# A change to a kernel

A Trainium2 kernel in raw Bass. Each change is traced through the code before it is run; then its result is given, and at the end why.

## The inputs

From the reference program:

~~~python
D_MODEL = 1024
BATCH = 1
SEQ = 128
DEPTH = 2
DEC_BATCH = 1
DEC_SEQ = 2048
PAST_LEN = 256
GRID_W = 64
N_MIXERS = 2
N_ATTN_LAYERS = (DEPTH + 1) // 2
N_MLSTM_LAYERS = DEPTH // 2
HEAD_DIM = 64
N_HEADS = D_MODEL // HEAD_DIM
N_KV_HEADS = N_HEADS // 4
GROUP = N_HEADS // N_KV_HEADS
WINDOW = 128
QBLK = 128
KWIN = QBLK + 2 * WINDOW
ROPE_BASE = 10000.0
ATTN_Q_DIM = N_HEADS * HEAD_DIM
ATTN_KV_DIM = N_KV_HEADS * HEAD_DIM
ATTN_IN_DIM = 2 * ATTN_Q_DIM + 2 * ATTN_KV_DIM
M_HEADS = 8
M_HD = D_MODEL // M_HEADS
M_DIM = M_HEADS * M_HD
M_CHUNK = 64
M_IN_DIM = 5 * M_DIM + 4 * M_HEADS
EPS = 1e-6
kernel_name = 'hybrid_dit_swa_mlstm_step'
_drawn_inputs = setup_inputs
def setup_inputs(seed: int = 0) -> dict:
    key = jax.random.key(seed)
    ks = jax.random.split(key, 24)
    def nrm(k, shape, s):
        return s * jax.random.normal(k, shape, dtype=jnp.float32)
    D = D_MODEL
    i_bias = nrm(ks[19], (N_MLSTM_LAYERS, 2, M_HEADS), 0.1)
    f_bias = 3.0 + nrm(ks[20], (N_MLSTM_LAYERS, 2, M_HEADS), 0.5)
    b_gates = jnp.stack([i_bias[:, 0], f_bias[:, 0], i_bias[:, 1], f_bias[:, 1]], axis=1).reshape(N_MLSTM_LAYERS, 4 * M_HEADS)
    return {
        'x_prompt': nrm(ks[0], (BATCH, SEQ, D), 1.0),
        'x_sample': nrm(ks[1], (DEC_BATCH, DEC_SEQ, D), 1.0),
        'cache_k': nrm(ks[2], (DEC_BATCH, N_ATTN_LAYERS, PAST_LEN, N_KV_HEADS, HEAD_DIM), 1.0),
        'cache_v': nrm(ks[3], (DEC_BATCH, N_ATTN_LAYERS, PAST_LEN, N_KV_HEADS, HEAD_DIM), 1.0),
        'state_C': nrm(ks[4], (DEC_BATCH, N_MLSTM_LAYERS, 2, M_HEADS, M_HD, M_HD), 0.5),
        'state_n': nrm(ks[5], (DEC_BATCH, N_MLSTM_LAYERS, 2, M_HEADS, M_HD), 0.5),
        'state_m': nrm(ks[6], (DEC_BATCH, N_MLSTM_LAYERS, 2, M_HEADS), 0.5),
        'c': nrm(ks[7], (DEC_BATCH, D), 1.0),
        'c_ctx': nrm(ks[8], (D,), 1.0),
        'attn_norm_w': 1.0 + nrm(ks[9], (N_ATTN_LAYERS, D), 0.02),
        'attn_ada_w': nrm(ks[10], (N_ATTN_LAYERS, D, 3 * D), 0.5 * D ** -0.5),
        'attn_ada_b': nrm(ks[11], (N_ATTN_LAYERS, 3 * D), 0.02),
        'attn_w_in': nrm(ks[12], (N_ATTN_LAYERS, D, ATTN_IN_DIM), D ** -0.5),
        'attn_sink': nrm(ks[13], (N_ATTN_LAYERS, N_HEADS), 0.5),
        'attn_w_out': nrm(ks[14], (N_ATTN_LAYERS, ATTN_Q_DIM, D), ATTN_Q_DIM ** -0.5),
        'mlstm_norm_w': 1.0 + nrm(ks[15], (N_MLSTM_LAYERS, D), 0.02),
        'mlstm_ada_w': nrm(ks[16], (N_MLSTM_LAYERS, D, 3 * D), 0.5 * D ** -0.5),
        'mlstm_ada_b': nrm(ks[17], (N_MLSTM_LAYERS, 3 * D), 0.02),
        'mlstm_w_in': nrm(ks[18], (N_MLSTM_LAYERS, D, M_IN_DIM), D ** -0.5),
        'mlstm_b_gates': b_gates,
        'mlstm_w_out': nrm(ks[21], (N_MLSTM_LAYERS, M_DIM, D), M_DIM ** -0.5),
        'final_norm_w': 1.0 + nrm(ks[22], (D,), 0.02),
    }
def setup_inputs(seed=0):
    import zlib
    import numpy as np
    out = dict(_drawn_inputs(seed))
    spreads = {}
    factors = {'state_m': 11.548,
     'attn_norm_w': 2.898,
     'attn_sink': 64.0,
     'final_norm_w': 21.443,
     'cache_k': 8.0,
     'cache_v': 8.0,
     'state_C': 3.294,
     'state_n': 3.922}
    for name, (base, spread) in spreads.items():
        noise = np.random.default_rng([zlib.crc32(name.encode()), seed]).standard_normal(out[name].shape)
        drawn = base * np.exp(spread * noise) if base else spread * noise
        out[name] = __import__('jax').numpy.asarray(drawn.astype(out[name].dtype))
    for name, factor in factors.items():
        out[name] = (out[name] * factor).astype(out[name].dtype)
    return out
~~~

## The kernel

This version passes the check below. Parts that the changes do not touch are left out, as marked.

~~~python
import math
from contextlib import ExitStack
import concourse.bass as bass
from concourse import mybir
F32 = mybir.dt.float32
F32R = mybir.dt.float32r
BF16 = mybir.dt.bfloat16
ALU = mybir.AluOpType
ACT = mybir.ActivationFunctionType
AX = mybir.AxisListType
ds = bass.ds
P = 128
D = 1024
KT = D // P
SAMPLE = 2048
NS = SAMPLE // P
CTX = NS
NT = NS + 1
# ... lines 19 to 21 left out
NKV = 4
NHEAD = 16
MH = 8
# ... lines 25 to 28 left out
NG = len(GROUPS)
# ... lines 30 to 52 left out
def at(n):
    return n + 1
class Shelf:
    def __init__(self, nc, base):
        self.nc, self.at = nc, base
    def __call__(self, name, shape, dtype=F32):
        t = self.nc.alloc_sbuf_tensor_at(name, shape, dtype, offset=self.at)
        self.at += 32 * math.ceil(math.prod(shape[1:]) / 8)
# ... lines 61 to 63 left out
def first_stage(E, s_first_lo):
    nc = E.nc
    tiles_only, gate_take, columns, late = (Shelf(nc, E.attn_where + x) for x in (0, 18432, 22528, 32000))
    sem = lambda n: E.semaphore(n)
# ... lines 68 to 72 left out
    s_ck, s_ckt, s_ckc, s_cko = (sem(x) for x in ("ck_loaded", "ck_turned", "ck_copied", "ck_stored"))
    s_ada = [sem(f"ada_loaded{j}") for j in range(6)]
# ... lines 75 to 92 stand in the diff
    sel = columns("sel", [P, 2])
    rows = [E.arena[:, 7, j * 512:(j + 1) * 512] for j in range(2)]
    gate_rows = [gate_take("gate_rows_biased", [34, D])[:, :],
                 E.arena[0:34, :, :].rearrange("p a n -> p (a n)")[:, 5 * D + 512:6 * D + 512]]
    grow, gbias = [t[0:2, :] for t in gate_rows], [t[32:34, :] for t in gate_rows]
# ... lines 98 to 104 stand in the diff
    hbank = [E.bank[4:6], E.bank[6:8]]
    x_src = lambda n: E.a["x_prompt"][0] if n == CTX else E.x_tile(n)
    cond_of = lambda n: 1 if n == CTX else 0
    is_gate = lambda n: n % 6 >= 4
# ... lines 109 to 117 stand in the diff
        if used_by[n] is not None:
            sp.wait_ge(s_prod, used_by[n] + 1)
        sp.dma_start(ada[n], w[0].rearrange("(p k) m -> p k m", k=KT)[:, :, c * 512:(c + 1) * 512]).then_inc(s_ada[n % 6], 16)
    def load_bias(sp, layer):
# ... lines 122 to 128 stand in the diff
        load_chunk(sp, 4)
        for r in range(2):
            for k in range(2):
                sp.dma_start(ckr[:, k, :, r, :], E.a["cache_k"][0, 0, k * P:(k + 1) * P]).then_inc(s_ck, 16)
        for c0, src in attn_kv_columns(E, 0):
            sp.dma_start(raw[:, :, c0:c0 + HD], src).then_inc(s_raw, 16)
        load_chunk(sp, 5)
        load_chunk(sp, 6)
        load_chunk(sp, 7)
# ... lines 138 to 144 stand in the diff
        load_chunk(sp, 8)
    def sync_ropes(sp):
        sp.wait_ge(s_prod, 9)
    def sync_last(sp):
        sp.wait_ge(s_grow, 4)
# ... lines 150 to 152 left out
    def gpsimd(pool):
        E.count_from_one(pool)
        for n in range(NT):
            pool.wait_ge(s_ha, n + 1)
            pool.wait_ge(s_hd, n + 1)
            if n == CTX:
# ... lines 159 to 165 stand in the diff
    def scalar(act):
        with nc.allow_non_contiguous_dma(reason="short vectors"):
            act.dma_start(cnd[:, 0, :], E.a["c"].rearrange("a (p k) -> p (a k)", k=KT)).then_inc(s_cond, 16)
            act.dma_start(cnd[:, 1, :], E.a["c_ctx"].rearrange("(p k) -> p k", k=KT)).then_inc(s_cond, 16)
            act.dma_start(E.ident[:, :], E.a["ident"]).then_inc(s_ident, 16)
            act.dma_start(vecrows[0:8, :], E.a["attn_norm_w"].rearrange("a (k p) -> (a k) p", p=P)).then_inc(s_vecrows, 16)
            act.dma_start(vecrows[8:24, :], E.a["attn_ada_b"][:, 0:2 * D].rearrange("a (k p) -> (a k) p", p=P)).then_inc(s_vecrows, 16)
            act.dma_start(vecrows[24:32, :], E.a["mlstm_norm_w"].rearrange("a (k p) -> (a k) p", p=P)).then_inc(s_vecrows, 16)
            act.dma_start(vecrows[32:48, :], E.a["mlstm_ada_b"][:, 0:2 * D].rearrange("a (k p) -> (a k) p", p=P)).then_inc(s_vecrows, 16)
# ... lines 175 to 184 stand in the diff
            load(n)
        def copy_rows(n):
            act.wait_ge(s_prod, n + 1)
# ... lines 188 to 192 left out
        def cached_keys():
            for x in range(2):
                act.wait_ge(s_ckt, x + 1)
                ins = act.copy(ckt[:, :, x, :], E.bank[1 + 2 * x][:, :].rearrange("p (h t) -> p h t", h=NKV))
            ins.then_inc(s_ckc, 1)
        act.wait_ge(s_silu, 2)
        stats(0)
# ... lines 200 to 213 stand in the diff
            for k in range(4):
                last = act.activation(htmp[n % 2][:, k, :], hbank[n % 2][0][:, k * P:(k + 1) * P], ACT.Identity,
# ... lines 216 to 219 left out
            if n + 1 in CHUNK_BEHIND:
                copy_rows(CHUNK_BEHIND[n + 1])
# ... lines 222 to 224 left out
    def vector(dve):
# ... lines 226 to 229 left out
        dve.tensor_scalar(cnd_e[:, :, :], cnd_e[:, :, :], 1.0, None, ALU.add).then_inc(s_silu, 1)
# ... lines 231 to 233 left out
        dve.tensor_tensor(silu[:, :, 0:2].rearrange("p k c -> p c k"), cnd[:, :, :], cnd_e[:, :, :], ALU.mult).then_inc(s_silu, 1)
        dve.wait_ge(s_ident, 16)
        dve.tensor_reduce(sel[:, :], E.ident[:, :].rearrange("p (g r) -> p r g", g=4)[:, 0:2, :], AX.X, ALU.add).then_inc(s_sel, 1)
        def reciprocal(n):
            dve.wait_ge(s_std, n + 1)
            dve.reciprocal(rs[:, n:n + 1], std[:, n:n + 1]).then_inc(s_rs, 1)
# ... lines 240 to 247 stand in the diff
                if is_gate(n - 2):
# ... lines 249 to 252 left out
        def gate_row(n):
# ... lines 254 to 257 left out
            dve.tensor_tensor(grow[layer][:, cols], row_bank(n)[0:2, :], gbias[layer][:, cols], ALU.add).then_inc(s_grow, 1)
        def mods(layer):
            dve.wait_ge(s_turned, 4 * layer + 4)
            v0 = layer * 24
            for c in range(2):
                column = lambda b: modps[b].rearrange("p (k r) -> p k r", r=2)[:, :, c]
                dve.tensor_tensor(E.hshift[:, layer, c, :], column(0), vecs[:, v0 + 8:v0 + 16], ALU.add)
                ins = dve.tensor_tensor(E.hscale[:, layer, c, :], column(1), vecs[:, v0 + 16:v0 + 24], ALU.add)
# ... lines 266 to 271 left out
        def modulate(n):
            dve.wait_ge(s_tp, n + 1)
# ... lines 274 to 276 left out
            for k in range(4, KT):
                last = dve.tensor_scalar(htmp[n % 2][:, k, :], hbank[n % 2][1][:, (k - 4) * P:(k - 3) * P],
                                         E.hscale[:, 0, c, k:k + 1], E.hshift[:, 0, c, k:k + 1], ALU.mult, ALU.add)
# ... lines 280 to 295 left out
        for n in range(NT):
            modulate(n)
            if n >= 1:
# ... lines 299 to 308 stand in the diff
    def turn_of(pe, n):
        layer, c = n // 6, n % 6
        pe.wait_ge(s_row, n + 1)
        if is_gate(n):
            pe.matmul(row_bank(n)[0:2, :], sel[:, :], rows[n % 2][:, :], start=True, stop=True).then_inc(s_gsum, 1)
            return
        if layer == 1:
            pe.wait_ge(s_mod, 1)
        for b in range(4):
            at0 = ((c % 2) * 4 + b) * 2
            ins = pe.matmul(modps[c // 2][:, at0:at0 + 2], rows[n % 2][:, b * P:(b + 1) * P], sel[:, :],
                            start=True, stop=True)
        ins.then_inc(s_turned, 1)
    def chunk_of(pe, n):
        pe.wait_ge(s_ada[n % 6], 16 * (n // 6 + 1))
        if n >= 5:
            pe.wait_ge(s_row, n)
            if is_gate(n - 1):
                pe.wait_ge(s_grow, gate_no(n - 1) + 1)
        elif n >= 2:
            pe.wait_ge(s_row, n - 1)
        for k in range(KT):
            q = k % 4
            ins = pe.matmul(row_bank(n)[32 * q:32 * q + 32, :], silu[:, k, :], ada[n][:, k, :],
                            start=(k < 4), stop=(k >= 4))
        ins.then_inc(s_prod, 1)
    def tensor(pe, first_keys):
        chunk, turn = (lambda n: chunk_of(pe, n)), (lambda n: turn_of(pe, n))
        def transposes(n):
            pe.wait_ge(s_xn, n + 1)
            if n >= 2:
                pe.wait_ge(s_ha, n - 1)
# ... lines 341 to 347 stand in the diff
        pe.transpose(vecps[:, 0:48], vecrows, E.ident[0:48, 0:48]).then_inc(s_vec, 1)
# ... lines 349 to 361 left out
        for t in range(2, NT):
            transposes(t)
            if t - 1 in CHUNK_BEHIND:
                turn(CHUNK_BEHIND[t - 1])
            if t == 4:
                pe.wait_ge(s_ck, 64)
                pe.wait_ge(s_row, 4)
                for x in range(2):
                    for h in range(NKV):
# ... lines 371 to 377 stand in the diff
            if t in CHUNK_BEHIND:
                chunk(CHUNK_BEHIND[t])
# ... lines 380 to 385 stand in the diff
    def __init__(self, E, ctx, tag, blocks_per_iter, buffers=None):
        nc = E.nc
        self.E, self.B = E, blocks_per_iter
        sb = lambda n, s, d=F32: ctx.enter_context(nc.sbuf_tensor(f"{tag}_{n}", s, d))
        sem = lambda n: E.semaphore(f"{tag}_{n}")
# ... lines 391 to 413 left out
    def act_hi(self, act, n, loads):
        act.wait_ge(self.s_raw, at(loads * 16))
        for half in range(2):
            if half == 0:
                act.wait_ge(self.s_used, at(n))
            else:
                act.wait_ge(self.s_unit, at(n * NG))
            k = slice(4 * half, 4 * half + 4)
            act.copy(self.hi[:, k, :], self.raw[:, k, :]).then_inc(self.s_hi, 1)
# ... lines 423 to 431 left out
        E = self.E
# ... lines 433 to 445 left out
def attn_kv_columns(E, kv):
    w_in = E.a["attn_w_in"][0].rearrange("(k p) m -> p k m", p=P)
    return [(0, w_in[:, :, ds(kv * HD + 2 * D, HD)]), (HD, w_in[:, :, ds(kv * HD + (2 * D + NKV * HD), HD)])]
def phase_attn(E):
    nc = E.nc
    SWAP = [(p + 16) % 32 for p in range(32)]
    with ExitStack() as ctx:
        sem = lambda n: E.semaphore(n)
# ... lines 454 to 462 left out
        q_hi = split("q_hi", E.arena_at + 3 * 4 * D, SAMPLE)
# ... lines 464 to 469 stand in the diff
        k_hi = sb("k_hi", [P, KREQ], F32R)
        sink = sb("sink", [P, NHEAD])
# ... lines 472 to 477 left out
        J = Projection(E, ctx, "attn", 5, E.first_w)
# ... lines 479 to 481 left out
        (s_shuf, s_cos, s_rope, s_gth, s_release, s_kdup, s_vT, s_vS, s_kvo, s_kvst, s_ckl, s_cvl,
         s_const, s_sin) = (sem(x) for x in (
# ... lines 484 to 495 left out
        E.og_tile = lambda t, j: t[:, :, (NT - 1 - j) * P:(NT - j) * P]
# ... lines 497 to 500 left out
        E.w_order = (1, 2, 0, 3, 4, 5, 6, 7)
# ... lines 502 to 504 left out
        ROPES = 3 * NG
# ... lines 506 to 534 left out
        def keys_part(i):
            if i == NG:
                return slice(0, PAST)
            t0, wl, wc = lat_ctx(i)
            return slice(KLAT + t0, KLAT + t0 + wl)
# ... lines 540 to 552 left out
        E.count_from_one = count_from_one
        S = first_stage(E, J.s_lo)
# ... lines 555 to 563 stand in the diff
                    col = (0 if kinds[m] == "q" else D) + (m - 1) // 2 * P
                    J.sp_load(sp, kv * 5 + m, [(0, w_in[:, :, kv * 2 * P + col:kv * 2 * P + col + P])])
                def rotary(kv, m, g):
                    rope = NG * (0, 1, 0, 2)[m] + g
                    t0, wl, wc = lat_ctx(g)
                    b, rows = rope % 2, HD if m == 0 else P
                    sp.wait_ge(s_rope, at(kv * ROPES + (rope - 1 if rope >= 2 else 0)))
                    if g == 0 and m != 1:
                        sp.wait_ge(s_S, at(kv * (2 * NU) + (NU if m == 3 else 0)))
                    sp.dma_start(cs[b][0:rows, :, 0:wl], E.a["rotary"][0:rows, :, t0:t0 + wl]).then_inc(s_cs[b], 16)
                def recip_rows(kv, sub):
                    i = kv * 2 + sub
                    sp.wait_ge(s_rope, at(kv * ROPES + NG * (2 + sub)))
                    for r in range(QUADS):
# ... lines 578 to 582 left out
                        for hh in range(2):
                            sp.dma_start(shuf[HD * hh:HD * hh + HD, :], E.recip_dram[i, r, hh:hh + 1, :].partition_broadcast(HD)).then_inc(s_rb, 16)
                def store(kv, sub):
                    sp.wait_ge(s_scaled, at((kv * 2 + sub + 1) * QUADS))
                    sp.wait_ge(s_og, at(kv * (2 * NT) + (sub + 1) * NT))
                    done = E.s_kept if (kv, sub) == (NKV - 1, 1) else s_ogst
                    sp.dma_start(E.ogT_dram[kv * 2 + sub], gT[:, :]).then_inc(done, 16)
                load_weights(0, 1)
                S.load_chunk(sp, 9)
# ... lines 592 to 597 stand in the diff
                    if kv:
                        load_weights(kv, 1)
                    for g in range(2, NG):
                        rotary(kv, 0, g)
                    if kv == 0:
                        sp.wait_ge(S.s_gst, 16)
# ... lines 604 to 613 left out
                    if kv == 0:
                        S.sync_last(sp)
# ... lines 616 to 627 left out
                    if last:
                        sp.wait_ge(J.s_unit, at(NKV * 5 * NG))
                        sp.wait_ge(s_rope, at(NKV * ROPES))
# ... lines 631 to 637 left out
                        sp.wait_ge(s_S, at(NKV * (2 * NU)))
                        sp.dma_start(spare[:, 3:5, :], w_out[:, 3:5, :]).then_inc(s_wo, 16)
                        sp.wait_ge(s_pT, at(NKV * (2 * NU)))
                        sp.wait_ge(s_scaled, at(2 * NKV * QUADS))
# ... lines 642 to 649 left out
                sp.wait_ge(s_kvst, at(32 * NKV))
                sp.wait_ge(s_wo, at(48))
            @block.gpsimd
            def _(pool):
                S.gpsimd(pool)
                pool.sem_inc(J.s_hi, 2)
                def head(kv, last):
                    rope = 0
                    for m, kind in enumerate(kinds):
                        if kind == "g":
                            sub = m // 2 - 1
                            bbase = kv * (2 * NT) + sub * NT
                            def sink_less_max(b):
# ... lines 663 to 665 left out
                                pool.tensor_tensor(sarg[:, b % 2, :], negm[:, b % 2, :],
                                                   sink[:, kv * 4 + 2 * sub:kv * 4 + 2 * sub + 2], ALU.add).then_inc(s_sarg, 1)
                            def scale(r):
# ... lines 669 to 673 left out
                                pool.tensor_tensor(g, g, shuf, ALU.mult).then_inc(s_scaled, 1)
# ... lines 675 to 678 left out
                            for b in range(NT):
# ... lines 680 to 688 left out
                                if last and m == 4 and b in (9, 13):
                                    n = (b - 9) // 4
                                    pool.wait_ge(s_ogl, at(16 * (n + 1)))
                                    pool.wait_ge(s_scaled, at((2 * NKV - 1) * QUADS + 1))
# ... lines 693 to 699 left out
                        for g in range(NG):
                            t0, wl, wc = lat_ctx(g)
# ... lines 702 to 713 stand in the diff
            @block.scalar
            def _(act):
                copy_rows = S.scalar(act)
                act.wait_ge(s_ready, 1)
                copy_rows(9)
                S.load_chunk(act, 10)
                J.act_hi(act, 1, 3)
                for kv in range(NKV):
# ... lines 722 to 728 stand in the diff
                        if wc:
                            act.wait_ge(s_release, at(kv * (5 * NG) + NG))
                        ins = act.copy(kT[HD:P, KLAT + t0:KLAT + t0 + wl], kT[0:HD, KLAT + t0:KLAT + t0 + wl])
# ... lines 732 to 739 left out
                    if kv == 0:
                        act.wait_ge(S.s_gst, 16)
                    act.wait_ge(s_pv, at(kv * (2 * NT)))
                    for r, (a, z) in enumerate(VGROUPS):
# ... lines 744 to 749 left out
                            ins = act.copy(vS[:, VT_REQ:VT_REQ + 1, :], src[:, CTX - a:CTX - a + 1, :])
# ... lines 751 to 768 stand in the diff
                            act.wait_ge(s_sarg, at(bbase + b + 1))
# ... lines 770 to 780 left out
                        def exponential(b, hh):
# ... lines 782 to 785 left out
                            act.activation(x, x, ACT.Exp, bias=negm[:, b % 2, hh:hh + 1], scale=-1.0,
                                           accum_out=rsum[:, b % 2, hh:hh + 1]).then_inc(s_p, 1)
                        act.wait_ge(s_rope, at(kv * ROPES + NG * (2 + sub)))
# ... lines 789 to 802 left out
                        for s in range(2, NT + 2):
                            if last and s == CTX:
                                act.wait_ge(s_wo, at(16))
                                act.wait_ge(s_S, at(NKV * (2 * NU) - 2))
# ... lines 807 to 812 left out
                        if last:
                            act.wait_ge(s_S, at(NKV * (2 * NU)))
                            act.wait_ge(s_nm, at(NKV * (2 * NU)))
# ... lines 816 to 818 left out
            def _(dve):
                copy_rows, gate_row, mods = S.vector(dve)
                dve.wait_ge(s_ready, 1)
                def rope_unit(kv, rope, m, rows, dst, off, req, g):
                    t0, wl, wc = lat_ctx(g)
# ... lines 824 to 834 stand in the diff
                    ins.then_inc(s_cos, 1)
                    if wc:
                        ins = dve.tensor_copy(dst[0:rows, req:req + P], bank[0:rows, wl:wl + P])
                    return ins
                def head(kv, last):
                    rope = 0
                    dve.wait_ge(s_const, at(16))
                    dve.wait_ge(s_nm, at(kv * (2 * NU)))
                    dve.tensor_scalar(nsk, sink[:, kv * 4:kv * 4 + 4].rearrange("p (a b) -> p a b", a=2), -1.0, None, ALU.mult).then_inc(s_nk, 1)
                    for m, kind in enumerate(kinds):
# ... lines 845 to 847 left out
                        def softmax_max(w):
# ... lines 849 to 858 left out
                            dve.tensor_tensor_reduce(x, y, window(b),
                                                     scale=-(HD ** -0.5), scalar=nsk[:, sub, hh:hh + 1],
                                                     op0=ALU.add, op1=ALU.min,
                                                     accum_out=negm[:, b % 2, hh:hh + 1]).then_inc(s_nm, 1)
# ... lines 863 to 869 left out
                        def denominators(b):
# ... lines 871 to 873 left out
                            dve.tensor_tensor(den[:, p, :], rsum[:, p, :], esink[:, p, :], ALU.add).then_inc(s_den, 1)
# ... lines 875 to 881 left out
                        def gate(b):
# ... lines 883 to 888 left out
                            if b < LONE:
                                dve.scalar_tensor_tensor(g, weighted, 0.5, g, ALU.mult, ALU.mult).then_inc(s_og, 1)
                                return
                            dve.scalar_tensor_tensor(g, spread, 0.5, g, ALU.mult, ALU.mult).then_inc(s_gr, 1)
                            dve.wait_ge(s_gr, at((kv * 2 + sub) * (NT - LONE) + b - LONE + 1))
                            dve.tensor_tensor(g, weighted, g, ALU.mult).then_inc(s_og, 1)
# ... lines 895 to 902 left out
                        for g in range(NG):
# ... lines 904 to 908 left out
                            if kind == "kv":
# ... lines 910 to 915 left out
                                rope += 1
# ... lines 917 to 924 left out
                            elif kind == "q":
                                if g == 0 and m == 3:
                                    dve.wait_ge(s_S, at(kv * (2 * NU) + NU))
                                ins = rope_unit(kv, rope, m, P, qT, 0, CTX * P, g)
                                if lat_ctx(g)[2]:
                                    ins.then_inc(s_release, 1)
                                else:
                                    dve.wait_ge(s_cos, at(kv * ROPES + rope + 1))
                                    dve.sem_inc(s_release, 1)
                                rope += 1
# ... lines 935 to 943 stand in the diff
                                    if m == 2:
# ... lines 945 to 948 left out
                                if g == 0 and m == 2:
                                    dve.wait_ge(s_vT, at(kv * 4 + 4))
                                    dve.wait_ge(s_nk, at(kv + 1))
                                    if kv == 0:
                                        dve.wait_ge(S.s_gst, 32)
# ... lines 954 to 959 left out
                                dve.scalar_tensor_tensor(gT[:, tok], gth[g % 2][:, 0:w], 1.0, unit_bank(kv, m, g)[:, 0:w],
                                                         ALU.add, ALU.mult).then_inc(s_release, 1)
# ... lines 962 to 992 left out
            def _(pe):
                def unit(kv, m, g, k0=0, k1=KT):
                    sub = m // 2 - 1
                    if k0 > 0 or (kv, m) == (0, 0):
                        pass
                    elif (kv, m) == (0, 1):
                        if g == 2:
                            pe.wait_ge(S.s_mod, 2)
                        pe.wait_ge(s_release, at((1, 2, 3, NG, NG + 1)[g]))
                    elif kinds[m] == "g":
                        if g == 0 and sub == 0:
                            pe.wait_ge(s_vS, at(kv * 3 + 3))
                        elif g == 0:
                            pe.wait_ge(s_pTA, at(kv * (2 * LONG) + LONG))
                            pe.wait_ge(s_pTB, at(kv * (2 * NT) + NT))
                        elif g == 2 and sub == 0:
                            pe.wait_ge(s_kvo, at(kv * 2 + 2))
                        elif g == 3:
                            pe.wait_ge(s_release, at(kv * NB + NG * m + 1))
                        elif g == 4 and sub == 1:
                            pe.wait_ge(s_og, at(kv * (2 * NT) + NT))
                    elif m != 1 and g < 4:
                        pe.wait_ge(s_nm, at(kv * (2 * NU) + (NU if m == 3 else 0) - (2 if g < 2 and (kv or m) else 0)))
                    else:
                        pe.wait_ge(s_release, at(kv * NB + NG * m + g - 3))
                    J.pe_slices(pe, kv * 5 + m, g, unit_bank(kv, m, g), k0, k1)
# ... lines 1019 to 1029 left out
                def keys_turned(kv):
                    pe.wait_ge(s_kdup, at(kv * NG + NG))
                    pe.transpose(E.bank[7][:, 0:P], kT[:, KREQ:KREQ + P], E.ident[:, :]).then_inc(s_vT, 1)
                def attend(kv, sub, after):
# ... lines 1034 to 1075 left out
                    def pv(b):
                        pe.wait_ge(s_og, at(bbase + b))
                        if b < LONE and b % 4 == 3:
                            pe.wait_ge(s_rd, at(bbase + b + 1))
                            pe.transpose(E.bank[6][0:8, P:2 * P], rden[:, b // 4, :, :].rearrange("p h b -> p (h b)"), E.ident[:, :]).then_inc(s_rq, 1)
# ... lines 1081 to 1104 left out
                    for s in range(2, NT + 3):
# ... lines 1106 to 1113 left out
                        if s == NT + 1 and (kv, sub) == (NKV - 1, 1):
                            pe.wait_ge(s_nm, at(NKV * (2 * NU)))
# ... lines 1116 to 1118 left out
                        if s == NT + 2 and (kv, sub) == (NKV - 1, 1):
# ... lines 1120 to 1134 left out
                def first_keys(g, k0=0, k1=KT):
                    if k0 == 0:
                        pe.wait_ge(s_ready, 1)
# ... lines 1138 to 1159 stand in the diff
                pe.wait_ge(S.s_grow, 4)
                for kv in range(NKV):
                    if kv:
                        for g in range(1, NG):
                            unit(kv, 0, g)
                    for g in range(NG if kv else 0):
                        unit(kv, 1, g)
# ... lines 1167 to 1171 left out
                    for g in range(1, NG):
                        unit(kv, 3, g)
                    attend(kv, 1, (kv + 1, 0) if kv + 1 < NKV else None)
# ... lines 1175 to 1182 left out
def first_output(E, L, take):
    nc = E.nc
    sem = lambda n: E.semaphore(f"{n}_out0")
    w_lo = E.w_low
    w_hi = E.w_hi
    xb = [take(f"xb{j}_out0", [P, D]) for j in (1, 0)][::-1]
# ... lines 1189 to 1192 left out
    ss, std, rs, gbias = small[:, 0:2], small[:, 2:4], small[:, 4:6], small[0:4 * MH, 6:7]
# ... lines 1194 to 1204 left out
    s_sq, s_std, s_rs, s_xn, s_tp, s_ha, s_hd, s_hi, s_lo = (sem(x) for x in (
# ... lines 1206 to 1208 left out
    s_x = [sem(f"x_loaded{j}") for j in range(2)]
# ... lines 1210 to 1218 left out
    def sync(sp):
        def load_og(n):
            if n >= 3:
                sp.wait_ge(s_y, n - 2)
            with nc.allow_non_contiguous_dma(reason="512-byte rows"):
                sp.dma_start(og_raw[n % 3], E.ogT_dram[:, :, n * P:(n + 1) * P].rearrange("k p t -> p k t")).then_inc(s_og[n % 3], 16)
        def load_x(n):
            if n >= 2:
                sp.wait_ge(s_xn, n - 1)
                sp.wait_ge(s_st[n % 2], 16 * (n // 2))
            sp.dma_start(xb[n % 2][:, :], E.a["x_prompt"][0] if n == CTX else E.x_tile(n)).then_inc(s_x[n % 2], 16)
        sp.dma_start(gw_raw.rearrange("p (k m) -> p k m", k=KT), m_in[:, :, 5 * D:5 * D + 4 * MH]).then_inc(s_gw, 16)
        sp.wait_ge(E.s_kept, 16)
        load_og(2)
        sp.dma_start(gbc[:, :], E.gates_dram[0, 0:1, :].partition_broadcast(P)).then_inc(s_g, 16)
        load_x(0)
        with nc.allow_non_contiguous_dma(reason="bias column"):
            sp.dma_start(gbias[:, :], E.a["mlstm_b_gates"].rearrange("a m -> m a")).then_inc(s_gbias, 16)
        for n in range(1, NT):
            load_x(n)
            if n + 2 < NT:
                load_og(n + 2)
        sp.wait_ge(s_t, NS)
        sp.dma_start(gbc[:, :], E.gates_dram[0, 1:2, :].partition_broadcast(P)).then_inc(s_g, 16)
        sp.wait_ge(s_y, NT)
    def gpsimd(pool):
# ... lines 1245 to 1256 left out
        for n in range(NT):
            pool.wait_ge(s_t, n + 1)
            pool.wait_ge(s_x[n % 2], 16 * (n // 2 + 1))
            settle(E, pool)
            pool.tensor_tensor(xb[n % 2][:, :], xb[n % 2][:, :], xn[n % 2][:, :], ALU.add).then_inc(s_x1, 1)
# ... lines 1262 to 1271 left out
    def scalar(act):
        def modulate(n):
            act.wait_ge(s_tp, n + 1)
# ... lines 1275 to 1288 left out
        for n in range(NT):
# ... lines 1290 to 1295 left out
            act.dma_start(E.x1_dram[n * P:(n + 1) * P, :], xb[j][:, :]).then_inc(s_st[j], 16)
# ... lines 1297 to 1431 left out
class GateTiles:
    def __init__(self, E, nat, shelf):
        self.E = E
        tile = lambda name, shape: shelf(f"gt_{name}", shape)
        sem = lambda n: E.semaphore(f"gt_{n}")
# ... lines 1437 to 1492 left out
    def dve(self, dve, s_consts, s_m0, J):
        E = self.E
# ... lines 1495 to 1504 left out
        for n, (rows, G, lf, b, U, R) in enumerate(sets):
# ... lines 1506 to 1509 left out
        for rows, G, lf, b, U, R in sets:
# ... lines 1511 to 1513 left out
        for rows, G, lf, b, U, R in sets:
            dve.tensor_tensor(pair(U), part(G, 0), pair(b), ALU.subtract).then_inc(self.s_U, 1)
        for n, (rows, G, lf, b, U, R) in enumerate(sets):
# ... lines 1517 to 1529 left out
        rows = E.bank[2][0:1, :].rearrange("p (x y c) -> p x y c", x=2, c=NS)
# ... lines 1531 to 1533 left out
        flat = lambda t: t[:, :, :].rearrange("p y c -> p (y c)")
# ... lines 1535 to 1569 left out
        E = self.E
# ... lines 1571 to 1582 left out
        E = self.E
# ... lines 1584 to 1596 left out
        E = self.E
# ... lines 1598 to 1607 left out
class FinalOutput:
    def __init__(self, E):
        self.E = E
        sem = lambda n: E.semaphore(f"{n}_out1")
# ... lines 1612 to 1621 left out
        self.xb = [slot(E.h_hi_full, j) for j in range(3)]
# ... lines 1623 to 1625 left out
        self.ss, self.std, self.rs = (E.h_hi_full[:, 0, 2048 + 2 * j:2050 + 2 * j] for j in range(3))
# ... lines 1627 to 1633 left out
        self.s_x = [sem(f"x_loaded{j}") for j in range(3)]
# ... lines 1635 to 1638 left out
        with self.E.nc.allow_non_contiguous_dma(reason="512-byte rows"):
# ... lines 1640 to 1645 left out
        E = self.E
# ... lines 1647 to 1689 left out
        E = self.E
# ... lines 1691 to 1708 left out
        E = self.E
# ... lines 1710 to 1742 left out
        E = self.E
# ... lines 1744 to 1773 left out
def phase_mlstm(E):
# ... lines 1775 to 1777 left out
    with ExitStack() as ctx:
        fixed = Shelf(nc, E.where)
        sb = lambda n, s, d=F32: fixed(f"m_{n}", s, d)
        sem = lambda n: E.semaphore(f"m_{n}")
        E.causal = sb("causal", [P, 2, P])
        E.cols = sb("gate_columns", [P, MH, NT, 3, 2])
        E.decay = sb("decay_factors", [P, 2, MH, NS])
# ... lines 1785 to 1802 left out
        J = Projection(E, ctx, "mlstm", 5, weights)
# ... lines 1804 to 1820 left out
        turned = E.bank[4][:, 0:P]
# ... lines 1822 to 1830 left out
        E.count_from_one = count_from_one
# ... lines 1832 to 1836 left out
        with nc.Block() as block:
            @block.sync
            def _(sp):
                def load(n, kind, h):
                    J.sp_load(sp, n, [(0, w_in[:, :, ds(h * P + COL[kind], P)])])
# ... lines 1842 to 2059 left out
            def _(dve):
# ... lines 2061 to 2066 left out
                def head(h, last):
# ... lines 2068 to 2102 left out
                    for s in range(STEPS):
                        if s < NT:
# ... lines 2105 to 2107 left out
                            S = E.bank[s % 2][:, 0:P].unsqueeze(1).to_broadcast([P, 2, P])
# ... lines 2109 to 2142 left out
            def _(pe):
# ... lines 2144 to 2162 left out
                def head(h, last):
                    def unit(u):
                        if u == 0:
                            pe.wait_ge(s_P, at(h * NT))
                        elif u == 2:
                            pe.wait_ge(s_hm, at(h * NT))
                        elif u == 3 and h == 0:
                            pe.wait_ge(L.s_done, 5)
                        elif 4 <= u < 4 + NA:
                            pe.wait_ge(s_relA, at(h * NA + u - 3))
                        elif u >= 4:
                            pe.wait_ge(s_relD, at(h * NG + u - 3 - NA))
                        J.pe_unit(pe, h * 5 + 1 + u // NG, u % NG, E.bank[u % 4])
# ... lines 2176 to 2267 left out
def build(nc, a, outs):
    E = Env()
    E.nc, E.a = nc, a
    (E.out_prompt, E.out_sample, new_k, new_v, E.new_C, E.new_n, E.new_m) = outs
    E.out_prompt = E.out_prompt[0]
    E.out_sample = E.out_sample[0]
    E.new_k = new_k[0, 0].rearrange("s h d -> s (h d)")
    E.new_v = new_v[0, 0].rearrange("s h d -> s (h d)")
    E.cache_v = a["cache_v"][0, 0].rearrange("(t p) h d -> p t (h d)", p=P)
    E.x_tile = lambda n: a["x_sample"][0, ds(n * P, P), :] if not isinstance(n, int) else a["x_sample"][0, n * P:(n + 1) * P, :]
    dram = lambda n, s: nc.dram_tensor(n, s, F32, kind="Internal").ap()
    E.gates_dram = dram("gate_rows", [2, 2, D])
    E.ckt_dram = dram("cached_keys_turned", [P, NKV * PAST])
    E.recip_dram = dram("reciprocals_by_token", [2 * NKV, 3, 2, 4 * P])
    E.ogT_dram = dram("gated_output", [KT, P, T])
    E.x1_dram = dram("layer0_output", [T, D])
    E.gate_dram = dram("gates_by_token", [4 * MH, SAMPLE])
    E.gate_ctx_dram = dram("gates_by_token_ctx", [4 * MH, P])
    E.rows_lat = dram("gate_rows_mlstm", [MH * NS, 4, P])
    E.rows_ctx = dram("gate_rows_mlstm_ctx", [MH, 4, P])
    with ExitStack() as ctx:
        sb = lambda n, s, d=F32: ctx.enter_context(nc.sbuf_tensor(n, s, d))
        E.s_tick = ctx.enter_context(nc.semaphore("tick"))
        E.s_kept = ctx.enter_context(nc.semaphore("last_attention_output_stored"))
# ... lines 2292 to 2295 left out
        E.semaphore = semaphore
        E.from_one = lambda: list(phase_semaphores)
# ... lines 2298 to 2301 left out
        E.start_at_one = start_at_one
# ... lines 2303 to 2308 left out
        E.PS = ctx.enter_context(nc.psum_tensor("psum", [P, 8, 512], F32))
        E.bank = [E.PS[:, b, :] for b in range(8)]
        E.ident = sb("ident", [P, P])
        E.eps = sb("eps", [P, 1])
        E.one = sb("one", [P, 1])
        E.hscale = sb("hscale", [P, 2, 2, KT])
        E.hshift = sb("hshift", [P, 2, 2, KT])
# ... lines 2316 to 2342 left out
def shape_constants():
# ... lines 2344 to 2348 left out
    own = np.zeros((P, P), f)
# ... lines 2350 to 2355 left out
    ar, ac = inv[:, None] * row[None, :], inv[:, None] * col[None, :]
# ... lines 2357 to 2372 left out
~~~

## The check

Each version is built for the chip and then run in the instruction-level simulator with its race detector on. The run must end, and the outputs must be finite and agree with the reference within bounds. A version can fail by a data race, a semaphore race, a deadlock, NaN or inf, wrong values, a read of memory that it has not written, or a refusal by the build. The simulator fills memory that was never written with NaN and refuses most reads of bytes that still belong to an earlier tile.

## Change 1, to the kernel above

~~~diff
--- before.py
+++ after.py
@@ -75,18 +75,19 @@
     s_prod, s_row, s_gsum, s_grow, s_gst, s_turned, s_mod = (sem(x) for x in (
         "adaln_products", "adaln_rows", "gate_rows_summed", "gate_rows_ready", "gate_rows_stored",
         "adaln_turned", "mod_vectors"))
-    NX = 4
+    NX = 10
     s_x = [sem(f"x_loaded{j}") for j in range(NX)]
     s_sq, s_std, s_rs, s_xn, s_tp, s_ha, s_hd, s_hi, s_lo = (sem(x) for x in (
         "sum_of_squares", "root_mean_square", "rms_reciprocal", "tokens_scaled", "transposed",
         "modulated_act", "modulated_dve", "hi_part", "lo_part"))
-    xb = [tiles_only(f"xb{j}", [P, D]) for j in range(4)]
+    own = [tiles_only(f"xb{j}", [P, D])[:, :] for j in range(4)]
     ss, std, rs = (tiles_only(x, [P, NT]) for x in ("ss", "std", "rs"))
     cnd, cnd_e = (tiles_only(x, [P, 2, KT]) for x in ("cnd", "cnd_e"))
     htmp = [columns(f"htmp{j}", [P, KT, P]) for j in range(2)]
     pair = [E.arena[:, 3:7, :].rearrange("p a (b m) -> p (a b) m", m=512), late("ada1", [P, KT, 512])[:, :, :]]
     unborn = [t[:, :, x * P:(x + 4) * P] for t in (E.h_full, E.h_hi_full) for x in (8, 12)]
     ada = pair + unborn + [pair[j] for j in (0, 1, 0, 1, 1, 1)]
+    unwritten = [E.h_full[:, k, 8 * P:16 * P] for k in range(6)]
     used_by = (None, None, None, None, None, None, 0, 1, 6, 7, 9, 10)
     silu = columns("silu", [P, KT, 32])
     vecs = columns("vecs", [P, 48])
@@ -98,7 +99,9 @@
     raw, w_hi, w_lo = E.first_w
     vecrows = rows[1][0:48, 0:P]
     junk = E.h_full[:, :, CTX * P:T]
-    ckr = late("ckr", [P, D])[:, :].rearrange("p (a h r d) -> p a h r d", a=2, h=NKV, r=2)
+    spot = late("ckr", [P, D])[:, :]
+    ckr = spot.rearrange("p (a h r d) -> p a h r d", a=2, h=NKV, r=2)
+    xb = own + unwritten + own + [spot] + own[0:2]
     ckt = E.h_hi_full[:, :, CTX * P:T].rearrange("p (h x) t -> p h x t", x=2)
     modps, vecps = [E.bank[0][:, 480 + j * 2 * KT:480 + (j + 1) * 2 * KT] for j in range(2)], E.bank[6]
     row_bank = lambda n: E.bank[2 + n % 2] if n < 4 else E.bank[2]
@@ -109,9 +112,9 @@
     gate_no = lambda n: 2 * (n // 6) + n % 6 - 4
     turn_no = lambda n: 4 * (n // 6) + n % 6
     AHEAD = 3
-    CHUNK_BEHIND = {2: 4, 4: 5, 6: 6, 9: 7, 12: 8}
-    KEYS_BEHIND = {6: (0, 0, 3), 7: (0, 3, 6), 8: (0, 6, 8), 10: (1, 0, 3), 11: (1, 3, 6), 12: (1, 6, 8),
-                   13: (2, 0, 3), 14: (2, 3, 6), 15: (2, 6, 8)}
+    CHUNK_BEHIND = {2: 4, 6: 5, 9: 6, 12: 7, 14: 8}
+    KEYS_BEHIND = {7: (0, 0, 3), 8: (0, 3, 6), 9: (0, 6, 7), 10: (0, 7, 8), 11: (1, 0, 3), 12: (1, 3, 4),
+                   13: (1, 4, 6), 14: (1, 6, 7), 15: (1, 7, 8), 16: (2, 0, 4)}
     def load_chunk(sp, n):
         layer, c = n // 6, n % 6
         w = E.a["attn_ada_w"] if layer == 0 else E.a["mlstm_ada_w"]
@@ -122,7 +125,7 @@
         b = E.a["attn_ada_b"] if layer == 0 else E.a["mlstm_ada_b"]
         for r in range(2):
             sp.dma_start(gbias[layer][r:r + 1, :], b[:, 2 * D:3 * D]).then_inc(s_bias, 16)
-    def sync(sp, load_sinks):
+    def sync(sp):
         for n in range(4):
             load_chunk(sp, n)
         load_bias(sp, 0)
@@ -138,7 +141,6 @@
         sp.wait_ge(s_ckc, 1)
         with nc.allow_non_contiguous_dma(reason="512-byte rows"):
             sp.dma_start(E.ckt_dram.rearrange("p (k t) -> p k t", k=KT), E.h_hi_full[:, :, CTX * P:T]).then_inc(s_cko, 16)
-        load_sinks()
         sp.dma_start(E.wmask[:, :], E.a["window_mask"]).then_inc(s_wmask, 16)
         sp.wait_ge(s_grow, 2)
         sp.dma_start(E.gates_dram[0], grow[0]).then_inc(s_gst, 16)
@@ -159,7 +161,7 @@
                 pool.wait_ge(s_cko, 16)
             settle(E, pool)
             pool.tensor_copy(E.h_hi[:, :, n * P:(n + 1) * P], htmp[n % 2][:, :, :]).then_inc(s_hi, 1)
-            if n == 3:
+            if n == 4:
                 pool.wait_ge(s_raw, 32)
                 settle(E, pool)
                 pool.tensor_copy(w_hi[:, :, :], raw[:, :, :]).then_inc(s_whi, 1)
@@ -175,10 +177,10 @@
         act.wait_ge(s_cond, 32)
         act.activation(cnd_e[:, :, :], cnd[:, :, :], ACT.Exp, scale=-1.0).then_inc(s_exp, 1)
         def load(n):
-            act.dma_start(xb[n % NX][:, :], x_src(n)).then_inc(s_x[n % NX], 16)
+            act.dma_start(xb[n], x_src(n)).then_inc(s_x[n % NX], 16)
         def stats(n):
             act.wait_ge(s_x[n % NX], 16 * (n // NX + 1))
-            act.activation(junk, xb[n % NX][:, :].rearrange("p (k t) -> p k t", k=KT), ACT.Square, accum_out=ss[:, n:n + 1]).then_inc(s_sq, 1)
+            act.activation(junk, xb[n].rearrange("p (k t) -> p k t", k=KT), ACT.Square, accum_out=ss[:, n:n + 1]).then_inc(s_sq, 1)
             act.wait_ge(s_sq, n + 1)
             act.activation(std[:, n:n + 1], ss[:, n:n + 1], ACT.Sqrt, bias=E.eps[:, 0:1], scale=1.0 / D).then_inc(s_std, 1)
         for n in range(3):
@@ -200,14 +202,18 @@
         load(3)
         stats(1)
         stats(2)
-        for n in range(2):
-            act.wait_ge(s_tp, n + 1)
-            load(n + NX)
+        act.wait_ge(s_prod, 4)
+        for n in range(4, 10):
+            load(n)
         act.wait_ge(s_mod, 1)
         for n in range(NT):
             act.wait_ge(s_tp, n + 1)
-            if 2 <= n and n + NX < NT:
-                load(n + NX)
+            if n < 4:
+                load(10 + n)
+            if n == 5:
+                load(14)
+            if n in (10, 11):
+                load(5 + n)
             if n >= 2:
                 act.wait_ge(s_lo, n - 1)
             c = cond_of(n)
@@ -240,8 +246,7 @@
         def scaled(n):
             reciprocal(n)
             dve.wait_ge(s_rs, n + 1)
-            x = xb[n % NX][:, :]
-            dve.tensor_scalar(x, x, rs[:, n:n + 1], None, ALU.mult).then_inc(s_xn, 1)
+            dve.tensor_scalar(xb[n], xb[n], rs[:, n:n + 1], None, ALU.mult).then_inc(s_xn, 1)
         def copy_rows(n):
             dve.wait_ge(s_prod, n + 1)
             if n >= 2:
@@ -299,10 +304,10 @@
                 low_part(n - 1)
             if n + 2 < NT:
                 scaled(n + 2)
-            if n == 4:
+            if n == 5:
                 dve.wait_ge(s_whi, 1)
                 dve.tensor_tensor(w_lo[:, :, :], raw[:, :, :], w_hi[:, :, :], ALU.subtract).then_inc(s_first_lo, 2)
-            if n in (3, 5):
+            if n in (3, 7):
                 gate_row(4 + n // 4)
         low_part(NT - 1)
         return copy_rows, gate_row, mods
@@ -341,7 +346,7 @@
                 pe.wait_ge(s_hd, n - 1)
             for k in range(KT):
                 last = pe.transpose(hbank[n % 2][k // 4][:, (k % 4) * P:(k % 4 + 1) * P],
-                                    xb[n % NX][:, k * P:(k + 1) * P], E.ident[:, :])
+                                    xb[n][:, k * P:(k + 1) * P], E.ident[:, :])
             last.then_inc(s_tp, 1)
         pe.wait_ge(s_ident, 16)
         pe.wait_ge(s_vecrows, 64)
@@ -371,7 +376,7 @@
                         ins = pe.transpose(E.bank[1 + 2 * x][:, h * P:(h + 1) * P],
                                            ckr[:, x, h, :, :].rearrange("p r d -> p (r d)"), E.ident[:, :])
                     ins.then_inc(s_ckt, 1)
-            if t == 6:
+            if t == 7:
                 pe.wait_ge(s_ckc, 1)
             if t in KEYS_BEHIND:
                 first_keys(*KEYS_BEHIND[t])
@@ -380,6 +385,7 @@
     S = Env()
     S.sync, S.sync_ropes, S.sync_last, S.load_chunk, S.load_bias = sync, sync_ropes, sync_last, load_chunk, load_bias
     S.gpsimd, S.scalar, S.vector, S.tensor, S.chunk_of, S.turn_of = gpsimd, scalar, vector, tensor, chunk_of, turn_of
+    S.s_prod = s_prod
     S.s_lo, S.s_ha, S.s_hd, S.s_mod, S.s_grow, S.s_gst = s_lo, s_ha, s_hd, s_mod, s_grow, s_gst
     return S
 class Projection:
@@ -464,6 +470,9 @@
         cs = [spare[:, 3 + b, :].rearrange("p (a n) -> p a n", a=2) for b in range(2)]
         shuf = spare[:, 5, 0:512]
         flat = spare[:, :, :].rearrange("p a n -> p (a n)")
+        second_shuf = flat[:, 6 * D + 512:7 * D]
+        two_shufs = lambda kv, rope: kv == 0 and rope < 2 * NG
+        shuf_of = lambda kv, rope: second_shuf if two_shufs(kv, rope) and rope % 2 else shuf
         prob = [flat[:, 5 * D + 512 + b * 640:5 * D + 512 + (b + 1) * 640] for b in range(4)]
         probT = [sb(f"probT{b}", [P, 10, P]) for b in range(2)]
         gth = [probT[1][:, :, :].rearrange("p t q -> p (t q)")[:, e * 512:(e + 1) * 512] for e in range(2)]
@@ -555,9 +564,7 @@
         with nc.Block() as block:
             @block.sync
             def _(sp):
-                def load_sinks():
-                    sp.dma_start(sink[:, :], E.a["attn_sink"].partition_broadcast(P)).then_inc(s_const, 16)
-                S.sync(sp, load_sinks)
+                S.sync(sp)
                 sp.wait_ge(s_ready, 1)
                 sp.sem_inc(J.s_raw, 32)
                 def load_weights(kv, m):
@@ -592,6 +599,7 @@
                 S.sync_ropes(sp)
                 rotary(0, 0, 0)
                 rotary(0, 0, 1)
+                sp.dma_start(sink[:, :], E.a["attn_sink"].partition_broadcast(P)).then_inc(s_const, 16)
                 S.load_bias(sp, 1)
                 for kv in range(NKV):
                     last = kv == NKV - 1
@@ -702,12 +710,13 @@
                             b = rope % 2
                             pool.wait_ge(s_shuf, at(kv * ROPES + rope + 1))
                             pool.wait_ge(s_cos, at(kv * ROPES + rope + 1))
-                            prod = pool.tensor_tensor(shuf[0:rows, 0:wl], shuf[0:rows, 0:wl],
+                            turned = shuf_of(kv, rope)[0:rows, 0:wl]
+                            prod = pool.tensor_tensor(turned, turned,
                                                       cs[b][0:rows, 1, 0:wl], ALU.mult)
                             prod.then_inc(s_sin, 1)
                             pool.wait_ge(s_sin, at(kv * ROPES + rope + 1))
                             o = dst[0:rows, off + t0:off + t0 + wl]
-                            pool.tensor_tensor(o, o, shuf[0:rows, 0:wl], ALU.add).then_inc(s_rope, 1)
+                            pool.tensor_tensor(o, o, turned, ALU.add).then_inc(s_rope, 1)
                             rope += 1
                 for kv in range(NKV):
                     head(kv, kv == NKV - 1)
@@ -722,7 +731,7 @@
                     for g in range(NG):
                         if g == 3 and kv:
                             J.act_hi(act, kv * 5 + 1, kv * 6 + 3)
-                        if g == 3 and kv == 0:
+                        if g == 2 and kv == 0:
                             S.load_chunk(act, 11)
                         t0, wl, wc = lat_ctx(g)
                         act.wait_ge(s_rope, at(kv * ROPES + g + 1))
@@ -751,18 +760,20 @@
                         ins.then_inc(s_vS, 1)
                     act.wait_ge(s_kvst, at(kv * 32))
                     if kv == 0:
-                        act.wait_ge(S.s_grow, 4)
+                        act.wait_ge(S.s_prod, 12)
                     act.wait_ge(s_vT, at(kv * 4 + 4))
                     act.copy(kvout[:, 0, :], E.bank[7][:, 0:HD]).then_inc(s_kvo, 1)
                     act.copy(kvout[:, 1, :], E.bank[6][:, 0:HD]).then_inc(s_kvo, 1)
                     if kv == 0:
+                        J.act_hi(act, 2, 4)
                         act.wait_ge(s_kdup, at(NG))
                         for g in range(NG):
                             act.copy(k_hi[:, keys_part(g)], kT[:, keys_part(g)]).then_inc(s_khi, 1)
                     act.wait_ge(s_ckl, at(kv * 16 + 16))
                     act.copy(k_hi[:, keys_part(NG)], kT[:, keys_part(NG)]).then_inc(s_khi, 1)
                     for sub in range(2):
-                        J.act_hi(act, kv * 5 + 2 + 2 * sub, kv * 6 + 4 + 2 * sub)
+                        if kv or sub:
+                            J.act_hi(act, kv * 5 + 2 + 2 * sub, kv * 6 + 4 + 2 * sub)
                         base = kv * (2 * NU) + sub * NU
                         bbase = kv * (2 * NT) + sub * NT
                         def sink_exp(b):
@@ -824,11 +835,11 @@
                     b = rope % 2
                     bank = unit_bank(kv, m, g)
                     dve.wait_ge(J.s_unit, at(kv * NB + NG * m + g + 1))
-                    dve.wait_ge(s_rope, at(kv * ROPES + rope))
+                    dve.wait_ge(s_rope, at(max(rope - 1, 0) if two_shufs(kv, rope) else kv * ROPES + rope))
                     if g == 0 and m != 1:
                         dve.wait_ge(s_scaled, at((kv * 2 + (1 if m == 3 else 0)) * QUADS))
                     settle(E, dve)
-                    dve.stream_shuffle(shuf[0:rows, 0:wl], bank[0:rows, 0:wl], SWAP).then_inc(s_shuf, 1)
+                    dve.stream_shuffle(shuf_of(kv, rope)[0:rows, 0:wl], bank[0:rows, 0:wl], SWAP).then_inc(s_shuf, 1)
                     dve.wait_ge(s_cs[b], at(kv * (16 * (8 - b)) + 16 * (rope // 2 + 1)))
                     ins = dve.tensor_tensor(dst[0:rows, off + t0:off + t0 + wl], bank[0:rows, 0:wl],
                                             cs[b][0:rows, 0, 0:wl], ALU.mult)
@@ -935,9 +946,9 @@
                                 if m == 1 and g < 3 and kv:
                                     keys_low(2 + g)
                                 if m == 1 and kv == 0:
-                                    if g in (1, 3):
+                                    if g in (0, 2):
                                         gate_row(10 + g // 2)
-                                    if g == 2:
+                                    if g == 1:
                                         copy_rows(11)
                             else:
                                 if g == 0:
@@ -1138,22 +1149,22 @@
                         pe.wait_ge(S.s_lo, GROUPS[g][1])
                     unit(0, 0, g, k0, k1)
                 S.tensor(pe, first_keys)
+                S.chunk_of(pe, 9)
+                first_keys(2, 4, KT)
                 pe.wait_ge(S.s_ha, NS)
                 pe.wait_ge(S.s_hd, NS)
                 first_keys(3)
-                S.chunk_of(pe, 9)
-                first_keys(4, 0, 3)
                 S.turn_of(pe, 9)
-                first_keys(4, 3, KT)
+                first_keys(4)
+                S.chunk_of(pe, 10)
                 unit(0, 1, 0)
-                S.chunk_of(pe, 10)
+                S.turn_of(pe, 10)
                 unit(0, 1, 1)
-                S.turn_of(pe, 10)
-                unit(0, 1, 2)
                 S.chunk_of(pe, 11)
                 values_turned(0)
+                unit(0, 1, 2)
+                S.turn_of(pe, 11)
                 unit(0, 1, 3)
-                S.turn_of(pe, 11)
                 unit(0, 1, 4)
                 pe.wait_ge(s_release, at(NG + 4))
                 keys_turned(0)
~~~

### Trace

1. Hunks in order.
   - `NX` 4→10: ten `s_x` semaphores. `xb` becomes a 17-entry list: own 0-3, `unwritten` 4-9 (rows of `h_full`, columns 8P:16P), own 10-13, `spot` (the bytes of `ckr`) 14, own[0:2] for 15 and 16.
   - `CHUNK_BEHIND` and `KEYS_BEHIND` are respread.
   - The sink load moves from `sync` to after the first two rotaries.
   - The weight splits move to Pool n=4 and DVE n=5. Loads are retimed. `gate_row(5)` moves to n=7, and the `s_ckc` wait to t=7.
   - A second shuffle buffer serves ropes 0-9 of kv 0, with a looser `s_rope` wait.
   - `load_chunk(11)` moves to g=2. ACT waits `s_prod` 12 instead of `s_grow` 4. `act_hi(2,4)` moves earlier.
   - The q-phase `gate_row` and `copy_rows` trips and the PE tail are reordered.

2. Do loads 4-9 hit live weights? `unborn` gives ada[2] and ada[3] in `h_full` 8P:16P, while ada[4] and ada[5] are in `h_hi_full`. ACT runs `act.wait_ge(s_prod, 4)`, so chunks 2 and 3 have been multiplied. ACT copies nothing before that wait, and stats(1) and stats(2) precede it, so the rows it needs come from elsewhere. `s_mod` 1 was already awaited there and needs those chunks too. No cycle.

3. Does the low part overwrite a token tile? `low_part(8)` is the first write to columns 8P:9P, across every k. It runs in DVE trip n=9, after `modulate(9)` waits `s_tp` 10. Transposes 0..9 are then done, so xb[4]..xb[9] are dead. Closed by that wait.

4. Reuse of slots.
   - load(10+n) at n=0..3 follows `s_tp >= n+1`, the last read of own[n].
   - load(15) at n=10 follows `s_tp` 11 (xb[10]); load(16) at n=11 follows `s_tp` 12 (xb[11]).
   - load(14) at n=5 follows `s_tp` 6. PE issued the `ckr` transposes at t=4 before transposes(5), and matmuls complete in program order by the Trainium skill's page on TensorE, so `ckr` is free.

5. Semaphores for those loads. Tile 10 reuses s_x[0] after stats(0) waited for 16. Tile 13 reuses s_x[3] once `s_tp` 4 proves stats(3) passed. Tiles 14, 15, 16 use s_x[4], [5], [6], whose first loads were consumed. No two DMAs share one semaphore in flight. stats asks 16*(n//10+1): 16, then 32. Correct.

6. Chunk schedule, loop by hand.
   - Chunk 4 at t=2, turn at t=3, `gate_row(4)` at DVE n=3.
   - Chunk 5 at t=6 needs `s_grow` 1; ACT copies it at n=5; turn at t=7; `gate_row(5)` at n=7, and 4+7//4=5.
   - Chunk 6 at t=9 needs `s_grow` 2, met by DVE n=7.
   - Chunk 7 at t=12, copied at n=11. Chunk 8 at t=14, copied at n=13, turned at t=15.
   - load_chunk(8) waits `s_prod` 7, set at t=9.
   - ada[5] in `h_hi` 12P:16P is read at t=6, before Pool writes tile 8 or later, which needs transposes(8).

   No circular wait.

7. Weight split. PE first needs `w_lo` at t=7. DVE produces it in trip 5, needing transposes(5) and Pool trip 4. Both precede t=7.

8. Can a turn with `start=True` in bank 0 break an open key group? The PSUM page of the Trainium skill says such a matmul clears bits over the whole bank. Turn 6 (t=10) falls within unit 0, turns 7 and 8 (t=13, t=15) within unit 1. Which unit is in bank 0? The `unit_bank` definition is left out, but `unit(0,1,2)` waits `S.s_mod` 2 and release 3, while g=0 and g=1 wait only releases 1 and 2. So unit 2 shares the bank holding `modps`, and units 0 and 1 do not. Unit 2 opens at t=16 with (2,0,4), after turn 8. Only `chunk_of(9)` in bank 2 comes before `first_keys(2, 4, KT)`; turn 9 comes later. No group is broken.

9. Slices are complete: unit 0 is 0-3,3-6,6-7,7-8; unit 1 is 0-3,3-4,4-6,6-7,7-8; unit 2 is 0-4,4-8. Each k0=0 slice starts no earlier than before, so `s_lo` is reachable.

10. Turn 9 writes bank 0 while DVE rope 2 may read unit 2 there. The columns differ (480 up), and the previous order left the pair without a visible wait as well. The time distance changes: turn 9 now precedes unit 4, and rope 2 may start sooner. A bank conflict remains possible, not shown.

11. Second shuffle buffer: flat 6D+512:7D.
    - Gate row 1 ends at 6D+512 and `rows` starts at 7D.
    - ada pair[0] covers it until chunk 8. DVE rope 1 runs after `modulate(16)`, which needs transposes(16), after t=14. Free.
    - Rope r waits for r-1 ropes finished, so rope r-2, the previous user of the same half, is done. Rope 10 returns to the full wait.
    - prob[1] and prob[2] overlap the buffer, and rope 9 uses it. The exponential waits for rope count 2*NG; the wait in front of the first score matmul is left out.

12. Sink. DVE waits `s_const` 17 at its head. SP reaches the load after load_weights(0,1), chunk 9 (`s_prod` 8) and `s_prod` 9, none needing the DVE head. rotary 0 and 1 wait only base values. No deadlock. If sink shares bytes with `spot`, `s_prod` 9 implies transposes(14) is complete.

13. PE tail.
    - Chunk 9, unit 2 rest, unit 3, turn 9 (ACT copied row 9), unit 4, chunk 10 (ACT loaded after `s_prod` 10), unit(0,1,0), turn 10, unit(0,1,1), chunk 11, values, unit(0,1,2), turn 11.
    - DVE: after rope(0,1,0) `gate_row(10)` needs turn 10; after g=1 `copy_rows(11)` needs chunk 11, which needs `s_grow` 3; after g=2 `gate_row(11)` needs turn 11, which needs row 11.
    - ACT issues load 11 at g=2, depending on ropes 0 and 1 and chunk 10. The copy of row 10 is left out, and chunk 10 is now earlier than before.

    The order is acyclic.

14. `act_hi(2,4)` waits for unit count 2*NG; `s_vT` 4 was awaited just above, and keys_turned follows unit(0,1,4). Raw load 4 lies in left-out SP lines. `s_prod` 12 covers the last weight chunk but not gate row 11; the placement of `kvout` is left out.

15. Forecast: the riskiest new access is the token tiles inside `h_full`, closed by `s_prod` 4 and by `s_tp` 10 ahead of `low_part(8)`. Remaining doubts are the early `kvout` copy, bank 0 timing and the prob overlap. A pass is expected.

Verdict before the run: it passes the check (chance of passing: 75 in 100).

### Result

The version passed the check. It also gave the right result on a Trainium2 chip.

## Why change 1 passed

A near version failed with a data race:

~~~text
RaceCondition: Single-core race (core 0)
WRITE(ckr_87) without proper synchronization with prior op WRITE(sink_66) that updates sink_loaded to 17, but this WRITE only waited on sink_loaded >= 0. Both are SDMA packets (numbered per (queue, engine) ring, over the whole run, in the order their producers registered them): prior is packets on HWDGE queue of SP (qSPDynamicHW) engines 0,1,2,3,4,5,6,7,8,9,10,11,12,13,14,15 (#17 on engine 0); current is packets on HWDGE queue of Activation (qActDynamicHW) engines 0,1,2,3,4,5,6,7,8,9,10,11,12,13,14,15 (#21 on engine 0): different DMA queues, and nothing but a waited semaphore orders packets ac [cut]
[cut]
~~~

From that version to this one:

~~~diff
--- before.py
+++ after.py
@@ -126,5 +126,5 @@
         for r in range(2):
             sp.dma_start(gbias[layer][r:r + 1, :], b[:, 2 * D:3 * D]).then_inc(s_bias, 16)
-    def sync(sp, load_sinks):
+    def sync(sp):
         for n in range(4):
             load_chunk(sp, n)
@@ -142,5 +142,4 @@
         with nc.allow_non_contiguous_dma(reason="512-byte rows"):
             sp.dma_start(E.ckt_dram.rearrange("p (k t) -> p k t", k=KT), E.h_hi_full[:, :, CTX * P:T]).then_inc(s_cko, 16)
-        load_sinks()
         sp.dma_start(E.wmask[:, :], E.a["window_mask"]).then_inc(s_wmask, 16)
         sp.wait_ge(s_grow, 2)
@@ -566,7 +565,5 @@
             @block.sync
             def _(sp):
-                def load_sinks():
-                    sp.dma_start(sink[:, :], E.a["attn_sink"].partition_broadcast(P)).then_inc(s_const, 16)
-                S.sync(sp, load_sinks)
+                S.sync(sp)
                 sp.wait_ge(s_ready, 1)
                 sp.sem_inc(J.s_raw, 32)
@@ -603,4 +600,5 @@
                 rotary(0, 0, 0)
                 rotary(0, 0, 1)
+                sp.dma_start(sink[:, :], E.a["attn_sink"].partition_broadcast(P)).then_inc(s_const, 16)
                 S.load_bias(sp, 1)
                 for kv in range(NKV):
~~~

The easiest place to break is the memory under `spot = late("ckr", [P, D])[:, :]`, now tile 14 of `xb` as well as the cached-key buffer. The near version's message shows that `sink` shares these bytes: `WRITE(ckr_87)` on the Activation queue had no ordering with `WRITE(sink_66)` on the SP queue and had waited on `sink_loaded >= 0`.

There `load_sinks()` ran inside `S.sync`, after `sp.wait_ge(s_ckc, 1)`. That wait protects the key transposes' reads of `ckr`, but not the later `load(14)`, which ACT issues at n=5 after `s_tp` 6. The write of `ckr_87` is likely that load. The message and the Trainium skill's DMA page give the same rule: DMAs on different queues are ordered only by a waited semaphore.

In this version the sink DMA stands after `S.sync_ropes(sp)`, whose line is `sp.wait_ge(s_prod, 9)`. The ninth product is chunk 8, which PE issues at t=14, after `transposes(14)`. Those transposes wait `s_xn` 15, hence the in-place scaling of tile 14, its statistics and its `s_x[4]` wait for 32. PE matmuls complete in program order by the skill's TensorE page. The landing, scaling and last read of tile 14 therefore all precede the sink write. DVE's `dve.wait_ge(s_const, at(16))` still precedes the sinks' first printed use.

The trace in hindsight. Step 12 decided it: it places the sink DMA behind `s_prod` 9 and derives that `transposes(14)` is complete. It could state the shared bytes only as "If sink shares bytes with `spot`"; the message confirms them. The last step names tiles inside `h_full` as the riskiest access and does not return to this pair.

Steps 2, 3, 8, 10, 11, 13 and 14 lean on left-out lines, among them the row copies, `low_part`, `unit_bank`, the wait before the first score matmul, the copy of row 10, raw load 4, and the placement of `kvout`. The pass shows that the simulator found no fault in bank 0, the `prob` overlap or `kvout`; the chip run gave a right result, without proving every timing safe.

To carry over. When a change reuses a staging buffer for a later DMA load, list every tensor that shares its bytes and check that each of their DMAs that comes after the new load, on any queue, waits on a semaphore that implies the new tile's last read, and that the new load is ordered behind each one that comes before it.
